# A change to a kernel

A Trainium2 kernel in raw Bass. Each change is traced through the code before it is run; then its result is given, and at the end why.

## The inputs

From the reference program:

~~~python
D_MODEL = 1024
BATCH = 1
SEQ = 1024
DEPTH = 1
HEAD_DIM = 64
N_SB_HEADS = 8
N_FOX_HEADS = 8
D_SB = N_SB_HEADS * HEAD_DIM
D_FOX = N_FOX_HEADS * HEAD_DIM
D_MIX = D_SB + D_FOX
D_IN = 3 * D_SB + 3 * D_FOX + D_MIX + N_FOX_HEADS
Q_BLOCK = 128
EPS = 1e-6
kernel_name = "hybrid_stickbreaking_fox_adaln"
_drawn_inputs = setup_inputs
def setup_inputs(seed: int = 0) -> dict:
    key = jax.random.key(seed)
    ks = jax.random.split(key, 12)
    x = jax.random.normal(ks[0], (BATCH, SEQ, D_MODEL), jnp.float32)
    c = jax.random.normal(ks[1], (BATCH, D_MODEL), jnp.float32)
    w_ada = jax.random.normal(ks[2], (DEPTH, D_MODEL, 3 * D_MODEL), jnp.float32) * (0.1 * D_MODEL ** -0.5)
    b_ada = jax.random.normal(ks[3], (DEPTH, 3 * D_MODEL), jnp.float32) * 0.02
    g_norm = 1.0 + 0.02 * jax.random.normal(ks[4], (DEPTH, D_MODEL), jnp.float32)
    w_in = jax.random.normal(ks[5], (DEPTH, D_MODEL, D_IN), jnp.float32) * (D_MODEL ** -0.5)
    b_f = (jnp.linspace(1.0, 6.0, N_FOX_HEADS, dtype=jnp.float32)[None, :]
           + 0.1 * jax.random.normal(ks[6], (DEPTH, N_FOX_HEADS), jnp.float32))
    g_grp = 1.0 + 0.02 * jax.random.normal(ks[7], (DEPTH, D_MIX), jnp.float32)
    w_out = jax.random.normal(ks[8], (DEPTH, D_MIX, D_MODEL), jnp.float32) * (D_MIX ** -0.5)
    g_final = 1.0 + 0.02 * jax.random.normal(ks[9], (D_MODEL,), jnp.float32)
    return {"x": x, "c": c, "w_ada": w_ada, "b_ada": b_ada, "g_norm": g_norm,
            "w_in": w_in, "b_f": b_f, "g_grp": g_grp, "w_out": w_out, "g_final": g_final}
def setup_inputs(seed=0):
    import zlib
    import numpy as np
    out = dict(_drawn_inputs(seed))
    spreads = {}
    factors = {'g_norm': 3.303, 'g_grp': 5.587, 'g_final': 2.848}
    for name, (base, spread) in spreads.items():
        noise = np.random.default_rng([zlib.crc32(name.encode()), seed]).standard_normal(out[name].shape)
        drawn = base * np.exp(spread * noise) if base else spread * noise
        out[name] = __import__('jax').numpy.asarray(drawn.astype(out[name].dtype))
    for name, factor in factors.items():
        out[name] = (out[name] * factor).astype(out[name].dtype)
    return out
~~~

## The kernel

This version passes the check below. Parts that the changes do not touch are left out, as marked.

~~~python
from contextlib import ExitStack
import numpy as np
import concourse.bass as bass
from concourse import mybir
def hybrid_trunk_kernel(nc, x, x_t, c, w_ada_t, const_cols, w_blocks, w_f, w_out, g_final, identity, out):
    fp32 = mybir.dt.float32
    fp32r = mybir.dt.float32r
    bf16 = mybir.dt.bfloat16
    ALU = mybir.AluOpType
    ACT = mybir.ActivationFunctionType
    P = 128
    SEQ, D = x.shape
    HD = 64
    DC = D // P
    TB = SEQ // P
    HALF = 512
    NHALF = SEQ // HALF
# ... lines 18 to 24 left out
    SCALE = HD ** -0.5
# ... lines 26 to 38 left out
    blocks = [(0, "q"), (0, "k"), (0, "v"), (-1, "f")]
    for p in range(PAIRS):
        if p + 1 < PAIRS:
            blocks += [(p + 1, "q"), (p + 1, "k"), (p, "g"), (p + 1, "v")]
        else:
# ... lines 44 to 50 stand in the diff
    k_units = [i for i, u in enumerate(units) if u[1] == "k"]
    def w_block(p, kind):
        t, j = p % 2, p // 2
        group = 6 + t if kind == "g" else 3 * t + "qkv".index(kind)
        return w_blocks[group * (N_TYPE // P) + j]
    first_pieces = [(0, 0), (0, 1), (0, 2)]
    for d in range(3, DC):
        first_pieces += [(1, d - 3), (0, d)]
    first_pieces += [(1, d) for d in range(DC - 3, DC)]
# ... lines 60 to 86 left out
    LO_UNITS = numbered([u for u in units if u[1] != "v"])
    LAST = PAIRS - 1
    Y_SPLIT = numbered([LAST - 1, LAST])
    jobs = [("w", h, m) for h in range(NHALF) for m in range(DC)]
    jobs += [("y", h, m) for m in range(LAST - 2) for h in range(NHALF)]
# ... lines 92 to 111 left out
    with ctx:
        def sb(name, shape, dt=fp32):
            return ctx.enter_context(nc.sbuf_tensor(name, shape, dt))
# ... lines 115 to 118 left out
        w_split_dram = nc.dram_tensor("w_split_scratch", (NHALF, 2, P, DC, HALF), fp32, kind="Internal").ap()
# ... lines 120 to 122 left out
        h_hi = sb("h_hi", [P, DC, SEQ], fp32r)
        w_raw = sb("w_raw", [P, DC, P])
        w_f_raw = sb("w_f_raw", [P, DC, 8])
        w_hi = sb("w_hi", [P, 2, DC, P], fp32r)
        w_lo = sb("w_lo", [P, 2, DC, P], fp32r)
        def sb_with_early(name, shape, early_shapes):
            base = (nc.sbuf_base + 31) // 32 * 32
            whole = sb(name, shape, fp32r)
# ... lines 131 to 140 left out
        h_lo, (_, x_rows) = sb_with_early("h_lo", [P, DC, SEQ], [[P, DC // 2, SEQ], [P, DC // 2, SEQ]])
# ... lines 142 to 145 left out
        work = sb("work", [P, 9, SEQ])
        U = [work[:, 0, :], work[:, 1, :]]
        R = [work[:, 2, :], work[:, 3, :]]
# ... lines 149 to 152 left out
        sq_sum = sb("sq_sum", [P, 2, SEQ])
        spare = sb("spare", [P, 2, HALF])
        gate_half = spare[:, 0, :]
        o_shift = spare[:, 1, :].rearrange("p (s n) -> p s n", s=2)
        ident = sb("ident", [P, P])
        ident_bf = sb("ident_bf", [P, P], bf16)
        mask_f = sb("mask_f", [P, 2, P])
# ... lines 160 to 166 stand in the diff
        g_grp_sb = small[:, 56:64]
# ... lines 168 to 173 stand in the diff
        rms_t = small[:, 128:144]
        ss_o = small[:, 144:160]
        b_f_sb = small[0:8, 64:65]
        row_max = small[:, 164:168]
        neg_max = small[:, 168:170]
        row_sum = small[:, 170:172]
        row_inv = small[:, 172:174]
        bf_neg = small[0:8, 174:175]
        ss_last = small[:, 175:176]
        psum = ctx.enter_context(nc.psum_tensor("psum", [P, 8, 512], fp32))
        PROJ = [psum[:, i, :] for i in range(8)]
        SCORE = [psum[:, 2, :], psum[:, 3, :], psum[:, 4, :]]
        TRANS = [psum[:, 5, :], psum[:, 6, :]]
        OUT = psum[:, 7, :]
# ... lines 188 to 202 left out
        s_ada = sem("s_ada")
        s_b1 = sem("s_b1")
        s_acol = sem("s_acol")
# ... lines 206 to 208 left out
        s_hhi = sem("s_hhi")
# ... lines 210 to 213 left out
        s_wraw = sem("s_wraw")
        s_wearly = [sem(f"s_wearly{i}") for i in range(3)]
        s_fzero = sem("s_fzero")
        s_whi = sem("s_whi")
        s_wlo = sem("s_wlo")
        s_proj = sem("s_proj")
# ... lines 220 to 269 left out
        s_finh = sem("s_finh")
        s_fin = sem("s_fin")
        s_fsq = sem("s_fsq")
        s_done = sem("s_done")
        s_xr = [sem(f"s_xr{i}") for i in range(TB)]
# ... lines 275 to 281 stand in the diff
            return x_late[:, d, :] if th else work[:, d // 2, (d % 2) * HALF:(d % 2 + 1) * HALF]
        def x_room(th, d):
            return x_late[:, d:d + 2, :] if th else work[:, d // 2, :].rearrange("p (a n) -> p a n", a=2)
        def raw_of(b):
            return (w_raw[:], w_early[:, 0], w_early[:, 1], w_f_raw[:])[b] if b < N_FIRST else w_raw[:]
        def w_parts(b):
            if b in (2, 3):
                flat = stacks[:, 1, :, :, :].rearrange("p h s (c n) -> p (h s) c n", n=P)
                return flat[:, 2 * (b - 2)], flat[:, 2 * (b - 2) + 1]
            return w_hi[:, b % 2], w_lo[:, b % 2]
# ... lines 292 to 304 left out
        w_flat = w_raw[:].rearrange("p c n -> p (c n)")
# ... lines 306 to 326 left out
        def _(sp):
            sp.dma_start(CUM[0], c[0:1, :].partition_broadcast(P)).then_inc(s_c, 16)
            def load_w(b):
                sp.wait_ge(s_wlo, 1 if b == N_FIRST else b)
                sp.dma_start(w_raw[:], w_block(*blocks[b])).then_inc(s_wraw, 16)
            def load_ada(n):
                if n == 6:
                    sp.wait_ge(s_cact, 1)
                before = ada_slot_before(n)
                if before is not None:
                    sp.wait_ge(s_ada, before + 1)
# ... lines 338 to 340 left out
            def load_x(th, j):
                sp.dma_start(x_room(th, 2 * j),
                             x_t[th, 2 * j:2 * j + 2].rearrange("c p n -> p c n")).then_inc(s_x[4 * th + j], 16)
            for j in range(4):
# ... lines 345 to 350 stand in the diff
                sp.dma_start(x_rows[:, t, :], x_tiles[4 + t]).then_inc(s_xrow[t], 16)
            for n in range(2, 6):
                load_ada(n)
            for j in range(4):
# ... lines 355 to 357 left out
            load_w(N_FIRST)
            for n in range(2 * DC, 2 * DC + LATE_SLOTS):
                load_ada(n)
            def store_gate():
                sp.wait_ge(s_gate, 1)
                sp.dma_start(gate_dram.rearrange("a (b p) -> p (a b)", p=P), a_cols,
                             allow_slow_non_contiguous=True).then_inc(s_gst, 16)
            def load_job(n):
                kind, half, m = jobs[n]
                cols = slice(half * HALF, (half + 1) * HALF)
                slot = n % 2
                if (n - 1) // DC != n // DC and kind == "w":
# ... lines 370 to 372 left out
                    sp.dma_start(gate_half, gate_dram[0:1, cols].partition_broadcast(P)).then_inc(s_grow, 16)
# ... lines 374 to 381 left out
                sp.dma_start(R[slot][:, 0:HALF], src[:, cols]).then_inc(s_jld[slot], 16)
# ... lines 383 to 420 left out
            for g in range(UNITS):
                p, i = g // STEPS, g % STEPS
                b = N_FIRST + 4 * p + i // 4 + 1
                if i % 4 == 0 and b < len(blocks):
# ... lines 425 to 479 left out
        def _(pool):
            nc.gpsimd.memset(mask_f[:], 0.0).then_inc(s_mask, 1)
            nc.gpsimd.memset(w_parts(N_FIRST - 1)[0].bitcast(fp32), 0.0).then_inc(s_fzero, 1)
            pool.wait_ge(s_mask, 1)
            nc.gpsimd.affine_select(out=mask_f[:, 0, :], in_=mask_f[:, 0, :], compare_op=ALU.is_gt, fill=MASKED,
                                    base=0, pattern=[[-1, P]], channel_multiplier=1).then_inc(s_mask, 1)
# ... lines 486 to 504 stand in the diff
                piece, hi = R[slot][:, 0:HALF], R[slot][:, HALF:2 * HALF]
                pool.wait_ge(s_jld[slot], 16 * (n // 2 + 1))
                if kind == "w":
                    pool.wait_ge(s_grow, 16 * (half + 1))
                    nc.gpsimd.tensor_tensor(piece, piece, gate_half, ALU.mult).then_inc(s_jsc, 1)
                    pool.wait_ge(s_jsc, n + 1)
                nc.gpsimd.tensor_scalar(hi.bitcast(fp32r), piece, 1.0, 1.0, ALU.mult, ALU.mult).then_inc(s_jhi, 1)
                pool.wait_ge(s_jhi, n + 1)
                nc.gpsimd.tensor_tensor(piece.bitcast(fp32r), piece, hi, ALU.subtract).then_inc(s_jlo, 1)
            def split_quarter(k):
                width = SEQ // QUARTERS
                piece, hi = gate_half[:, 0:width], gate_half[:, width:2 * width]
                pool.wait_ge(s_qld, 16 * (k + 1))
                nc.gpsimd.tensor_scalar(hi.bitcast(fp32r), piece, 1.0, 1.0, ALU.mult, ALU.mult).then_inc(s_qhi, 1)
                pool.wait_ge(s_qhi, k + 1)
                nc.gpsimd.tensor_tensor(piece.bitcast(fp32r), piece, hi, ALU.subtract).then_inc(s_qlo, 1)
            def load_y_parts(m):
# ... lines 522 to 529 left out
                elif m < 4:
                    hi, lo = y_parts(m)
                    pool.dma_start(lo, y_split_dram[m, :, 0, :]).then_inc(s_ypl[m], 16)
                    pool.dma_start(hi, y_split_dram[m, :, 1, :]).then_inc(s_ypl[m], 16)
                else:
                    pool.dma_start(stacks[:, 1, 0, 0:2, :], y_split_dram[m]).then_inc(s_ypl[m], 16)
            def load_wo(kind, half):
                rows = slice(kind * DC // 2, (kind + 1) * DC // 2)
# ... lines 538 to 545 stand in the diff
                nc.gpsimd.tensor_tensor(U[g % 2][:, 0:n - 1], U[g % 2][:, 0:n - 1], R[g % 2][:, 1:n],
                                        ALU.mult).then_inc(s_prob, 1)
            def fx_probs(g):
                n = (g % TB + 1) * P
                pool.wait_ge(s_inv, FX_UNIT[g])
                nc.gpsimd.tensor_scalar(U[g % 2][:, 0:n], U[g % 2][:, 0:n], row_inv[:, g % 2:g % 2 + 1], 1.0,
                                        ALU.mult, ALU.mult).then_inc(s_prob, 1)
            def gate_pair(p):
                pool.wait_ge(s_pvd, (p + 1) * STEPS // 2)
                pool.wait_ge(s_plo, LO_UNITS[p, "g", 1])
                nc.gpsimd.tensor_tensor(G_T, G_T, O_T, ALU.mult).then_inc(s_y, 1)
            def add_squares(p):
                pool.wait_ge(s_sqa, p + 1)
                nc.gpsimd.tensor_tensor(sq_sum[:, p % 2, :], sq_sum[:, p % 2, :], VT, ALU.add).then_inc(s_sq, 1)
            split_w(N_FIRST)
            sb_probs(0)
            sb_probs(1)
            for g in range(UNITS):
# ... lines 564 to 572 left out
                b = N_FIRST + 4 * p + i // 4 + 1
                if i % 4 == 0 and b < len(blocks):
                    split_w(b)
                before = (p, i - 1)
                if before in JOB_AT:
                    do_job(JOB_AT[before])
                if before in QUARTER_AT:
                    split_quarter(QUARTER_AT[before])
# ... lines 581 to 586 left out
                if p == LAST:
# ... lines 588 to 593 left out
                    if i == 6:
                        pool.wait_ge(s_proj, len(units))
# ... lines 596 to 603 left out
                        pool.wait_ge(s_score, S_PIECE[LAST * STEPS + TB - 1, 1])
                        load_y_parts(5)
            pool.wait_ge(s_pvd, GROUPS)
            pool.wait_ge(s_t, T_ITEM["T", UNITS - 1, 1])
            nc.gpsimd.tensor_tensor(SQUARES, O_T, O_T, ALU.mult).then_inc(s_sq, 1)
# ... lines 609 to 615 stand in the diff
            nc.scalar.activation(CUM[1], CUM[0], ACT.Sigmoid).then_inc(s_csig, 1)
            act.wait_ge(s_ones, 1)
            nc.scalar.activation(root_first, ones, ACT.Sqrt)
            def x_squares():
                for d in range(DC):
                    if d % 2 == 0:
                        act.wait_ge(s_x[d // 2], 16)
                    if d >= 2:
                        act.wait_ge(s_xadd, max(1, d - 2))
                    nc.scalar.activation(x_sq[:, d % 2, :], x_tile(0, d), ACT.Square).then_inc(s_xsq, 1)
            def row_squares(t):
                act.wait_ge(s_xrow[t], 16)
                nc.scalar.activation(x_rows[:, t, :], x_rows[:, t, :], ACT.Square,
                                     accum_out=ss_x[:, 4 + t:5 + t]).then_inc(s_ssx, 1)
            def x_roots(h):
                act.wait_ge(s_rv, h + 1)
                nc.scalar.activation(rms_s[:, 4 * h:4 * h + 4], rms_v[:, 4 * h:4 * h + 4], ACT.Sqrt).then_inc(s_rs, 1)
            def roots_down(h):
                act.wait_ge(s_rdown, h + 1)
                nc.scalar.activation(roots[:, h, :], psum[:, ROOT_BANK[h], :], ACT.Copy).then_inc(s_rall, 1)
            def split_first_w(b):
                hi = w_parts(b)[0]
                if b == 0:
                    act.wait_ge(s_wraw, 16)
                else:
                    act.wait_ge(s_wearly[b - 1], 16)
                if blocks[b][1] == "f":
# ... lines 643 to 653 stand in the diff
                st = p % 2
                cols = slice(th * HALF, (th + 1) * HALF)
                if first:
                    act.wait_ge(s_proj, u + 1)
                if kind == "k":
                    for a in range(2):
                        src = bank[a * HD:(a + 1) * HD, :]
                        if a == 0 and first or a == 1 and second:
                            nc.scalar.activation(stacks[0:HD, st, a, 1, cols], src, ACT.Copy)
                            nc.scalar.activation(stacks[HD:P, st, a, 1, cols], src,
# ... lines 664 to 667 left out
                if kind == "q":
                    nc.scalar.activation(stacks[0:HD, st, 0, 0, cols], bank[0:HD, :], ACT.Copy, scale=SCALE)
                    nc.scalar.activation(stacks[0:HD, st, 1, 0, cols], bank[HD:P, :], ACT.Copy,
                                         scale=SCALE).then_inc(s_phi, 1)
                elif kind == "v":
                    if p >= 4:
                        act.wait_ge(s_sq, squares_added(p - 2))
                    nc.scalar.activation(VT[:, cols], bank, ACT.Copy).then_inc(s_phi, 1)
                elif kind == "g":
                    if p == LAST:
                        act.wait_ge(s_wlo, len(blocks))
# ... lines 679 to 682 left out
                    nc.scalar.activation(gate_of(p)[:, cols], bank, ACT.Sigmoid).then_inc(s_phi, 1)
                else:
                    nc.scalar.activation(CUM[1][0:8, cols], bank[F_LO:F_LO + 8, :], ACT.Copy).then_inc(s_phi, 1)
            def scores_out(g):
                for j, (a, e) in enumerate(pieces(g)):
                    if is_sb(g):
# ... lines 689 to 696 left out
                        nc.scalar.activation(R[g % 2][:, a:e], bank, ACT.Sigmoid, scale=-1.0).then_inc(s_sig, 1)
                if not is_sb(g):
                    n = (g % TB + 1) * P
                    act.wait_ge(s_max, FX_UNIT[g])
                    nc.scalar.activation(U[g % 2][:, 0:n], U[g % 2][:, 0:n], ACT.Exp, bias=neg_max[:, g % 2:g % 2 + 1],
# ... lines 702 to 712 left out
            def vt_out(p, j):
                n = T_ITEM["V", p, j]
                act.wait_ge(s_t, n)
                if (p, j) == (1, 0):
                    act.wait_ge(s_ada, 3 * DC)
                bank = TRANS[(n - 1) % 2].rearrange("p (b d) -> p b d", d=P)
                for a in range(2):
                    last = nc.scalar.activation(v_stack[:, p % 2, a, 4 * j:4 * j + 4, 0:HD],
                                                bank[:, :, a * HD:(a + 1) * HD], ACT.Copy)
                last.then_inc(s_thi, 1)
# ... lines 723 to 734 left out
            def last_squares():
                assert D == 2 ** (2 * (D.bit_length() // 2))
                t = TB - 1
                for half, done, sums in ((0, s_finh, ss_x[:, t:t + 1]), (1, s_fin, ss_last)):
                    act.wait_ge(done, 1 if half == 0 else TB)
                    place = (t % 2) * D + half * HALF
                    nc.scalar.activation(pt_hi[:].rearrange("p a n -> p (a n)")[:, place:place + HALF],
                                         RES[t][:, half * HALF:(half + 1) * HALF], ACT.Square, scale=D ** -0.5,
# ... lines 743 to 745 left out
                                     ACT.Sqrt).then_inc(s_rs, 1)
            def final_square(t):
                act.wait_ge(s_fin, t + 1)
                nc.scalar.activation(pt_hi[:].rearrange("p a n -> p (a n)")[:, (t % 2) * D:(t % 2 + 1) * D], RES[t],
                                     ACT.Square, accum_out=ss_x[:, t:t + 1]).then_inc(s_fsq, 1)
# ... lines 751 to 774 stand in the diff
                act.wait_ge(s_plo, LO_UNITS[-1, "f", 1])
                nc.scalar.activation(CUM[1][0:8, :], G_T[0:8, :], ACT.Abs, bias=b_f_sb).then_inc(s_fa, 1)
                act.wait_ge(s_fa, 1)
                nc.scalar.activation(CUM[1][0:8, :], CUM[1][0:8, :], ACT.Exp, scale=-1.0).then_inc(s_fa, 1)
                act.wait_ge(s_fa, 2)
# ... lines 780 to 786 stand in the diff
                p, i = g // STEPS, g % STEPS
                u = 2 * N_FIRST + 8 * p + i // 2
                if p == LAST and i == SUMS_AT + 1:
                    act.wait_ge(s_rv, 3)
                    nc.scalar.activation(rms_s[:, 0:TB], rms_v[:, 0:TB], ACT.Sqrt).then_inc(s_rs, 1)
# ... lines 792 to 805 left out
                if i % 2 == 1 and u < len(units):
                    proj_out(u, second=False)
                if i % 2 == 0 and 2 * N_FIRST < u < len(units) + 1:
# ... lines 809 to 825 left out
        def _(dve):
            refined = [0]
            def inverse_root(y, v, s, t, number):
# ... lines 829 to 832 left out
                nc.vector.tensor_tensor(t, y, y, ALU.mult).then_inc(s_rn, 1)
                dve.wait_ge(s_rn, steps + 2)
                nc.vector.tensor_tensor(t, t, v, ALU.mult).then_inc(s_rn, 1)
                dve.wait_ge(s_rn, steps + 3)
                nc.vector.tensor_scalar(t, t, -0.5, 1.5, ALU.mult, ALU.add).then_inc(s_rn, 1)
                dve.wait_ge(s_rn, steps + 4)
                nc.vector.tensor_tensor(y, y, t, ALU.mult).then_inc(s_rn, 1)
                dve.wait_ge(s_rn, steps + 5)
                refined[0] += 5
            def mean_square(v, ss, n):
                nc.vector.tensor_scalar(v, ss, 1.0 / n, EPS, ALU.mult, ALU.add).then_inc(s_rv, 1)
            def x_roots(h):
                if h == 0:
                    dve.wait_ge(s_xsum, 1)
                    mean_square(rms_v[:, 0:4], psum[:, SUM_BANK, 0:4], D)
                else:
                    dve.wait_ge(s_ssx, 4)
                    mean_square(rms_v[:, 4:8], ss_x[:, 4:8], D)
                dve.wait_ge(s_rv, h + 1)
                inverse_root(rms_y[:, 4 * h:4 * h + 4], rms_v[:, 4 * h:4 * h + 4], rms_s[:, 4 * h:4 * h + 4],
                             rms_t[:, 4 * h:4 * h + 4], h + 1)
                for t in range(4):
                    last = nc.vector.tensor_scalar(root_diag[:, 1 - h, t * P:(t + 1) * P], ident[:],
                                                   rms_y[:, 4 * h + t:4 * h + t + 1], None, ALU.mult)
                last.then_inc(s_diag, 1)
# ... lines 858 to 864 left out
            nc.vector.tensor_tensor(CUM[0], CUM[0], CUM[1], ALU.mult).then_inc(s_cact, 1)
            dve.wait_ge(s_cact, 1)
            def ada_column(n):
                stage = ada_stage(n)
                dve.wait_ge(s_wa[ada_slot(n)], 16 * ada_loads(n))
                col = ada_column_of(n)
# ... lines 871 to 886 stand in the diff
                dve.wait_ge(s_x[4 * th + d // 2], 16)
                dve.wait_ge(s_acol, d + 1)
                if n >= 2:
                    dve.wait_ge(s_hlo, n - 1)
                nc.vector.scalar_tensor_tensor(out=spare[:, n % 2, :], in0=x_tile(th, d), scalar=a_cols[:, d:d + 1],
                                               in1=roots[:, th, :], op0=ALU.mult, op1=ALU.mult).then_inc(s_xscaled, 1)
            def h_lo_piece(n):
# ... lines 894 to 900 stand in the diff
                p, kind, th = units[u]
                bank = PROJ[proj_bank(u)]
                st = p % 2
                cols = slice(th * HALF, (th + 1) * HALF)
                if kind == "v":
                    return
                if kind == "k":
                    for a in range(2):
                        if a == 0 and first or a == 1 and second:
# ... lines 910 to 913 left out
                            for half in range(2):
                                last = nc.vector.tensor_tensor(
                                    stacks[half * HD:(half + 1) * HD, st, a, 2, cols], bank[a * HD:(a + 1) * HD, :],
                                    stacks[0:HD, st, a, 1, cols].bitcast(fp32), ALU.subtract)
                            if a == 1:
                                last.then_inc(s_plo, 1)
# ... lines 920 to 923 left out
                if kind == "q":
                    for a in range(2):
                        last = nc.vector.scalar_tensor_tensor(
                            out=stacks[HD:P, st, a, 0, cols], in0=bank[a * HD:(a + 1) * HD, :], scalar=SCALE,
                            in1=stacks[0:HD, st, a, 0, cols].bitcast(fp32), op0=ALU.mult, op1=ALU.subtract)
                    last.then_inc(s_plo, 1)
                elif kind == "g":
                    gate = gate_of(p)[:, cols]
                    nc.vector.scalar_tensor_tensor(out=gate, in0=bank, scalar=g_grp_sb[:, p_col(p):p_col(p) + 1],
                                                   in1=gate, op0=ALU.mult, op1=ALU.mult).then_inc(s_plo, 1)
                else:
                    nc.vector.tensor_tensor(G_T[0:8, cols], bank[0:8, :], CUM[1][0:8, cols],
                                            ALU.add).then_inc(s_plo, 1)
            def p_col(p):
                return (p % 2) * (PAIRS // 2) + p // 2
            def scores_out(g):
                n = (g % TB + 1) * P
                if is_sb(g):
                    dve.wait_ge(s_sig, SB_PIECE[g, len(pieces(g)) - 1])
                    nc.vector.tensor_tensor_scan(R[g % 2][:, 0:n][:, ::-1], R[g % 2][:, 0:n][:, ::-1],
                                                 R[g % 2][:, 0:n][:, ::-1], 1.0, ALU.mult,
# ... lines 945 to 953 left out
                for j, (a, e) in enumerate(pieces(g)):
                    dve.wait_ge(s_score, S_PIECE[g, j])
                    nc.vector.tensor_tensor_reduce(
                        out=U[slot][:, a:e], in0=SCORE[(S_PIECE[g, j] - 1) % 3][:, 0:e - a],
                        in1=CUM[unit(g)[1]][:, a:e], scale=1.0, scalar=LOWEST, op0=ALU.add, op1=ALU.max,
# ... lines 959 to 965 left out
            def values_out(q):
# ... lines 967 to 972 left out
                nc.vector.tensor_tensor(O_T[a * HD:(a + 1) * HD, qb * P:(qb + 2) * P], OUT[0:HD, 0:2 * P],
                                        o_shift[a * HD:(a + 1) * HD, q % 2, :], ALU.add).then_inc(s_pvd, 1)
            def vt_out(p, j):
# ... lines 976 to 978 left out
                for a in range(2):
                    last = nc.vector.tensor_tensor(v_stack[:, p % 2, a, 4 * j:4 * j + 4, HD:P],
                                                   bank[:, :, a * HD:(a + 1) * HD],
                                                   v_stack[:, p % 2, a, 4 * j:4 * j + 4, 0:HD].bitcast(fp32),
                                                   ALU.subtract)
                last.then_inc(s_tfree, 1)
            def squares_out(p):
# ... lines 986 to 989 left out
                cols = slice((p % 2) * TB, (p % 2 + 1) * TB)
                nc.vector.tensor_tensor(ss_o[:, cols], TRANS[(n - 1) % 2][:, 0:TB], ss_o[:, cols],
                                        ALU.add).then_inc(s_tfree, 1)
            def pt_out(g):
                for j, (a, e) in enumerate(tgroups(g)):
# ... lines 995 to 998 left out
                    nc.vector.tensor_tensor(pt_lo[:, a:e, q0:q0 + P], bank, pt_hi[:, a:e, q0:q0 + P].bitcast(fp32),
                                            ALU.subtract).then_inc(s_tfree, 1)
            def sb_part_out(n):
# ... lines 1002 to 1006 left out
                nc.vector.scalar_tensor_tensor(out=half, in0=PROJ[n % 2], scalar=rms_y[:, t:t + 1], in1=half,
                                               op0=ALU.mult, op1=ALU.add).then_inc(s_osb, 1)
            def forget_sums():
                nc.vector.tensor_scalar(bf_neg, b_f_sb, -1.0, None, ALU.mult).then_inc(s_f, 1)
                dve.wait_ge(s_f, 1)
                dve.wait_ge(s_fa, 1)
                nc.vector.tensor_scalar(G_T[0:8, :], G_T[0:8, :], -1.0, bf_neg, ALU.mult, ALU.add).then_inc(s_f, 1)
# ... lines 1014 to 1017 left out
                nc.vector.tensor_tensor_scan(CUM[0][0:8, :], G_T[0:8, :], CUM[1][0:8, :], 0.0, ALU.add,
                                             ALU.add).then_inc(s_f, 1)
            def split_y(m, source):
                hi, lo = y_parts(m)
                n = Y_SPLIT[m]
                nc.vector.tensor_copy(hi, source).then_inc(s_yhi, 1)
                dve.wait_ge(s_yhi, n)
                nc.vector.tensor_tensor(lo, source, hi.bitcast(fp32), ALU.subtract).then_inc(s_ylo, 1)
# ... lines 1026 to 1032 stand in the diff
                    dve.wait_ge(s_xadd, d - 1)
                nc.vector.tensor_tensor(root_diag[:, 0, :], x_sq[:, 0, :] if d == 1 else root_diag[:, 0, :],
# ... lines 1035 to 1055 stand in the diff
                p, i = g // STEPS, g % STEPS
                if g + 1 < UNITS and not is_sb(g + 1):
                    inverse_sum(g + 1)
                u = 2 * N_FIRST + 8 * p + i // 2
                if p == LAST and i > SB_FROM:
# ... lines 1061 to 1070 left out
                if p == 0 and i == GATE_FROM + DC:
                    dve.wait_ge(s_ada, 3 * DC)
                    nc.vector.scalar_tensor_tensor(out=a_cols[:], in0=ada[:, 2 * DC:3 * DC], scalar=1.0,
                                                   in1=b_ada_sb[:, 2 * DC:3 * DC], op0=ALU.add,
                                                   op1=ALU.add).then_inc(s_gate, 1)
# ... lines 1076 to 1090 left out
                if i % 2 == 1 and u < len(units):
                    proj_out(u, second=False)
                if i % 2 == 0 and 2 * N_FIRST < u < len(units) + 1:
# ... lines 1094 to 1097 left out
            nc.vector.tensor_tensor(GATE_LAST, GATE_LAST, O_T, ALU.mult).then_inc(s_y, 1)
# ... lines 1099 to 1105 left out
            def add_parts(t):
# ... lines 1107 to 1113 left out
                if t == TB - 1:
                    for half, in_psum, done in ((0, s_oph, s_finh), (1, s_op, s_fin)):
                        dve.wait_ge(in_psum, 1 if half == 0 else TB)
                        nc.vector.scalar_tensor_tensor(out=tile[:, half, :], in0=psum[:, 2 * (t % 4) + half, :],
                                                       scalar=rms_y[:, TB + t:TB + t + 1], in1=tile[:, half, :],
                                                       op0=ALU.mult, op1=ALU.add).then_inc(done, 1)
                    return
                nc.vector.scalar_tensor_tensor(out=tile, in0=psum[:, 2 * (t % 4):2 * (t % 4) + 2, :],
                                               scalar=rms_y[:, TB + t:TB + t + 1], in1=tile, op0=ALU.mult,
                                               op1=ALU.add).then_inc(s_fin, 1)
            def mean_of_tile(t):
                if t == TB - 1:
                    dve.wait_ge(s_fsq, TB + 1)
                    nc.vector.scalar_tensor_tensor(out=row_max[:, t % 2:t % 2 + 1], in0=ss_x[:, t:t + 1], scalar=EPS,
                                                   in1=ss_last, op0=ALU.add, op1=ALU.add).then_inc(s_rv, 1)
# ... lines 1129 to 1131 left out
            def final_norm(t):
# ... lines 1133 to 1135 left out
                for cols in [slice(0, D)] if t < TB - 1 else [slice(0, HALF), slice(HALF, D)]:
                    nc.vector.scalar_tensor_tensor(out=RES[t][:, cols], in0=RES[t][:, cols],
                                                   scalar=row_inv[:, slot:slot + 1], in1=CUM[1][:, cols],
                                                   op0=ALU.mult, op1=ALU.mult).then_inc(s_done, 1)
# ... lines 1140 to 1148 left out
        def _(pe):
            pe.wait_ge(s_id, 16)
            def sum_x_squares():
                pe.wait_ge(s_xadd, DC - 1)
                for t in range(4):
                    last = nc.tensor.matmul(psum[:, SUM_BANK, t:t + 1], root_diag[:, 0, t * P:(t + 1) * P], ones,
                                            start=True, stop=True)
                last.then_inc(s_xsum, 1)
            def spread_roots(th):
                pe.wait_ge(s_diag, th + 1)
                nc.tensor.matmul(psum[:, ROOT_BANK[th], :], ones_square[:], root_diag[:, 1 - th, :], start=True,
                                 stop=True).then_inc(s_rdown, 1)
            def first_piece(n):
                th, d = first_pieces[n]
                cols = slice(th * HALF, (th + 1) * HALF)
# ... lines 1164 to 1173 stand in the diff
                    nc.tensor.matmul(bank, hi, h_hi[:, d, cols], start=(d == 0), stop=False)
                    if blocks[b][1] != "f":
                        nc.tensor.matmul(bank, lo, h_hi[:, d, cols], start=False, stop=False)
                    if d == DC - 1:
                        pe.wait_ge(s_hlo, n + 1)
                        nc.tensor.matmul(bank, hi, h_lo[:, d, cols], start=False, stop=True).then_inc(s_proj, 1)
# ... lines 1180 to 1187 stand in the diff
                b = block_no[p, kind]
                bank = PROJ[proj_bank(u)]
                cols = slice(th * HALF, (th + 1) * HALF)
                if first == 0:
                    pe.wait_ge(s_wlo, b + 1)
                    earlier = [v for v in range(u) if proj_bank(v) == proj_bank(u)]
                    if earlier:
                        before = units[earlier[-1]]
                        if before[1] == "v":
                            pe.wait_ge(s_phi, earlier[-1] + 1)
                        else:
                            pe.wait_ge(s_plo, LO_UNITS[before])
                for c_ in range(first, last_chunk):
                    hi, lo = (w[:, c_, :] for w in w_parts(b))
                    nc.tensor.matmul(bank, hi, h_hi[:, c_, cols], start=(c_ == 0), stop=False)
                    nc.tensor.matmul(bank, hi, h_lo[:, c_, cols], start=False, stop=False)
                    last = nc.tensor.matmul(bank, lo, h_hi[:, c_, cols], start=False, stop=(c_ == DC - 1))
                if last_chunk == DC:
                    last.then_inc(s_proj, 1)
            def scores(g):
# ... lines 1208 to 1211 left out
                if g == 2:
                    pe.wait_ge(s_phi, unit_no[0, "v", 0] + 1)
                if g == 4 or g % STEPS == 0 and g > 0:
                    pe.wait_ge(s_plo, LO_UNITS[p, "k", 1])
                for j, (c0, c1) in enumerate(pieces(g)):
                    n = S_PIECE[g, j]
                    bank = SCORE[(n - 1) % 3]
                    if n > 3:
                        before = piece_list[n - 4]
                        if is_sb(before[0]):
                            pe.wait_ge(s_sig, SB_PIECE[before])
                        else:
                            pe.wait_ge(s_logit, FX_PIECE[before])
                    diagonal = c1 == (qb + 1) * P
                    nc.tensor.matmul(bank[:, 0:c1 - c0], q, stacks[:, p % 2, a, 1, c0:c1], start=True, stop=False)
                    last = nc.tensor.matmul(bank[:, 0:c1 - c0], q, stacks[:, p % 2, a, 2, c0:c1], start=False,
                                            stop=not diagonal)
                    if diagonal:
                        last = nc.tensor.matmul(bank[:, c1 - c0 - P:c1 - c0], ident_bf[:],
                                                mask_bf[:, 0 if is_sb(g) else 1, :], start=False, stop=True)
                    last.then_inc(s_score, 1)
# ... lines 1233 to 1237 left out
            def transpose_v(p, j):
                pe.wait_ge(s_phi, unit_no[p, "v", j] + 1)
# ... lines 1240 to 1242 left out
                for k in range(4):
                    last = nc.tensor.transpose(bank[:, k * P:(k + 1) * P],
                                               VT[:, (4 * j + k) * P:(4 * j + k + 1) * P], ident[:])
                last.then_inc(s_t, 1)
            def transpose_probs(g):
# ... lines 1248 to 1250 left out
                for j, (a, e) in enumerate(tgroups(g)):
                    bank = next_bank(("T", g, j))
                    for k in range(a, e):
                        last = nc.tensor.transpose(bank[:, (k - a) * P:(k - a + 1) * P],
                                                   U[g % 2][:, k * P:(k + 1) * P], ident[:])
                    last.then_inc(s_t, 1)
            def sum_squares(p):
# ... lines 1258 to 1260 left out
                for t in range(TB):
                    last = nc.tensor.matmul(bank[:, t:t + 1], squares[:, t * P:(t + 1) * P], ones, start=True, stop=True)
                last.then_inc(s_t, 1)
            def values(q):
# ... lines 1265 to 1267 left out
                if q == 0:
                    pe.wait_ge(s_phi, unit_no[0, "v", 1] + 1)
                if q >= 1:
                    pe.wait_ge(s_pvd, q)
                for k in range(qb + 2):
                    c0 = 0 if k <= qb else P
                    for n, src in enumerate((pt_hi, pt_lo)):
                        last = nc.tensor.matmul(OUT[:, c0:2 * P], v_stack[:, p % 2, a, k, :], src[:, k, c0:2 * P],
                                                start=(k == 0 and n == 0), stop=(k == qb + 1 and n == 1))
                last.then_inc(s_pv, 1)
            def out_products(bank, kind, t, half, pairs):
                for j in pairs:
                    m = kind * (PAIRS // 2) + j
                    hi, lo = y_parts(2 * j + kind)
                    yh, yl = hi[:, t * P:(t + 1) * P], lo[:, t * P:(t + 1) * P]
                    cols = slice(half * HALF, (half + 1) * HALF)
                    for k, (y_, w_) in enumerate(((yh, h_hi), (yh, h_lo), (yl, h_hi))):
                        last = nc.tensor.matmul(psum[:, bank, :], y_, w_[:, m, cols], start=(j == 0 and k == 0),
                                                stop=(j == PAIRS // 2 - 1 and k == 2))
                return last
# ... lines 1288 to 1301 left out
            def fx_part(t, pairs):
# ... lines 1303 to 1314 left out
                for half in range(2):
                    last = out_products(2 * (t % 4) + half, 1, t, half, pairs)
                    if t == TB - 1 and half == 0:
                        last.then_inc(s_oph, 1)
                if pairs[-1] == PAIRS // 2 - 1:
                    last.then_inc(s_op, 1)
# ... lines 1321 to 1331 left out
            for g in range(UNITS):
                p, i = g // STEPS, g % STEPS
                u = 2 * N_FIRST + 8 * p + i // 2
                if 0 < g and u < len(units) and (p + 1 < PAIRS or i < 4):
# ... lines 1336 to 1363 left out
def kernel(x, c, w_ada, b_ada, g_norm, w_in, b_f, g_grp, w_out, g_final):
    import concourse.bacc as bacc
    from concourse.bass_utils import run_bass_kernel_spmd
    def columns(v):
        return np.ascontiguousarray(np.asarray(v).reshape(-1, 128).T)
# ... lines 1369 to 1378 left out
    consts = np.ascontiguousarray(np.concatenate([columns(b_ada), columns(g_norm), columns(g_grp), b_f_rows], 1))
# ... lines 1380 to 1398 left out
~~~

## The check

Each version is built for the chip and then run in the instruction-level simulator with its race detector on. The run must end, and the outputs must be finite and agree with the reference within bounds. A version can fail by a data race, a semaphore race, a deadlock, NaN or inf, wrong values, a read of memory that it has not written, or a refusal by the build. The simulator fills memory that was never written with NaN and refuses most reads of bytes that still belong to an earlier tile.

## Change 1, to the kernel above

~~~diff
--- before.py
+++ after.py
@@ -44,7 +44,8 @@
             blocks += [(p, "g")]
     N_FIRST = 4
     F_LO = 32
-    units = [(p, kind, h) for h in range(NHALF) for p, kind in blocks[:N_FIRST]]
+    units = [(p, kind, 0) for p, kind in blocks[:N_FIRST]]
+    units += [(p, kind, 1) for p, kind in (blocks[0], blocks[3], blocks[1], blocks[2])]
     units += [(p, kind, h) for p, kind in blocks[N_FIRST:] for h in range(NHALF)]
     block_no = {b: i for i, b in enumerate(blocks)}
     unit_no = {u: i for i, u in enumerate(units)}
@@ -160,7 +161,7 @@
         mask_bf = sb("mask_bf", [P, 2, P], bf16)
         ones_square = sb("ones", [P, P])
         ones = ones_square[:, 0:1]
-        small = sb("small", [P, 192])
+        small = sb("small", [P, 200])
         ada = small[:, 0:24]
         b_ada_sb = small[:, 24:48]
         g_norm_sb = small[:, 48:56]
@@ -168,6 +169,7 @@
         a_cols = small[:, 176:184]
         root_first = small[:, 184:185]
         ss_x = small[:, 72:80]
+        shift = small[:, 192:200]
         rms_v = small[:, 80:96]
         rms_s = small[:, 96:112]
         rms_y = small[:, 112:128]
@@ -275,7 +277,7 @@
         s_store = [sem(f"s_store{i}") for i in range(TB)]
         block = ctx.enter_context(nc.Block())
         def proj_bank(u):
-            return (2, 3, 4, 5, 0, 1, 7, 6)[u] if u < 2 * N_FIRST else u % 2
+            return (2, 3, 4, 5, 0, 6, 1, 7)[u] if u < 2 * N_FIRST else u % 2
         SUM_BANK = 0
         ROOT_BANK = (1, 6)
         def x_tile(th, d):
@@ -345,6 +347,7 @@
                 load_x(0, j)
             for n in range(2):
                 load_ada(n)
+            sp.dma_start(w_raw[:], w_block(0, "q")).then_inc(s_wraw, 16)
             sp.dma_start(w_early[:, 0], w_block(0, "k")).then_inc(s_wearly[0], 16)
             sp.dma_start(w_early[:, 1], w_block(0, "v")).then_inc(s_wearly[1], 16)
             for t in range(4):
@@ -486,19 +489,13 @@
             nc.gpsimd.affine_select(out=mask_f[:, 1, :], in_=mask_f[:, 1, :], compare_op=ALU.is_ge, fill=MASKED,
                                     base=0, pattern=[[-1, P]], channel_multiplier=1).then_inc(s_mask, 1)
             def split_w(b):
-                if b >= N_FIRST:
-                    before = b - N_FIRST if b < N_FIRST + 2 else b - 2
-                    pool.wait_ge(s_proj, unit_no[blocks[before] + (1,)] + 1)
+                before = b - N_FIRST if b < N_FIRST + 2 else b - 2
+                pool.wait_ge(s_proj, unit_no[blocks[before] + (1,)] + 1)
                 hi, lo = w_parts(b)
-                if b >= N_FIRST:
-                    pool.wait_ge(s_wraw, 16 * (b - N_FIRST + 2))
-                    nc.gpsimd.tensor_scalar(hi, w_raw[:], 1.0, 1.0, ALU.mult, ALU.mult).then_inc(s_whi, 1)
+                pool.wait_ge(s_wraw, 16 * (b - N_FIRST + 2))
+                nc.gpsimd.tensor_scalar(hi, w_raw[:], 1.0, 1.0, ALU.mult, ALU.mult).then_inc(s_whi, 1)
                 pool.wait_ge(s_whi, b + 1)
-                if blocks[b][1] == "f":
-                    nc.gpsimd.tensor_tensor(hi[:, :, F_LO:F_LO + 8], raw_of(b), hi[:, :, 0:8].bitcast(fp32),
-                                            ALU.subtract).then_inc(s_wlo, 1)
-                    return
-                nc.gpsimd.tensor_tensor(lo, raw_of(b), hi.bitcast(fp32), ALU.subtract).then_inc(s_wlo, 1)
+                nc.gpsimd.tensor_tensor(lo, w_raw[:], hi.bitcast(fp32), ALU.subtract).then_inc(s_wlo, 1)
             def do_job(n):
                 kind, half, m = jobs[n]
                 slot = n % 2
@@ -538,8 +535,6 @@
                 cols = slice(half * HALF, (half + 1) * HALF)
                 pool.dma_start(h_lo[:, rows, cols], w_split_dram[half, 0, :, rows, :]).then_inc(s_wol[2 * kind + half], 16)
                 pool.dma_start(h_hi[:, rows, cols], w_split_dram[half, 1, :, rows, :]).then_inc(s_wol[2 * kind + half], 16)
-            for b in range(N_FIRST):
-                split_w(b)
             def sb_probs(g):
                 n = (g % TB + 1) * P
                 pool.wait_ge(s_scan, SB_UNIT[g])
@@ -609,7 +604,6 @@
         @block.scalar
         def _(act):
             act.dma_start(ident[:], identity).then_inc(s_id, 16)
-            act.dma_start(w_raw[:], w_block(0, "q")).then_inc(s_wraw, 16)
             act.dma_start(small[:, 24:65], const_cols).then_inc(s_const, 16)
             act.dma_start(w_f_raw[:], w_f).then_inc(s_wearly[2], 16)
             act.wait_ge(s_c, 16)
@@ -643,11 +637,19 @@
                     act.wait_ge(s_fzero, 1)
                     hi = hi[:, :, 0:8]
                 nc.scalar.activation(hi, raw_of(b), ACT.Copy).then_inc(s_whi, 1)
+            def norm_columns(d):
+                act.wait_ge(s_b1, 1)
+                act.wait_ge(s_ada, 2 * d + 2)
+                nc.scalar.activation(shift[:, d:d + 1], ada[:, d:d + 1], ACT.Identity, bias=b_ada_sb[:, d:d + 1])
+                nc.scalar.activation(a_cols[:, d:d + 1], ada[:, DC + d:DC + d + 1], ACT.Identity,
+                                     bias=b_ada_sb[:, DC + d:DC + d + 1],
+                                     scale=g_norm_sb[:, d:d + 1]).then_inc(s_acol, 1)
             def h_piece(n):
                 th, d = first_pieces[n]
                 act.wait_ge(s_xscaled, n + 1)
+                act.wait_ge(s_acol, d + 1)
                 nc.scalar.activation(h_hi[:, d, th * HALF:(th + 1) * HALF], spare[:, n % 2, :], ACT.Identity,
-                                     bias=ada[:, d:d + 1]).then_inc(s_hhi, 1)
+                                     bias=shift[:, d:d + 1]).then_inc(s_hhi, 1)
             def proj_out(u, first=True, second=True):
                 p, kind, th = units[u]
                 bank = PROJ[proj_bank(u)]
@@ -751,24 +753,28 @@
                 act.wait_ge(s_rv, 5 + t)
                 nc.scalar.activation(row_sum[:, t % 2:t % 2 + 1], row_max[:, t % 2:t % 2 + 1],
                                      ACT.Sqrt).then_inc(s_rs, 1)
+            x_squares()
+            norm_columns(0)
+            x_roots(0)
             split_first_w(0)
-            x_squares()
             split_first_w(1)
-            x_roots(0)
+            roots_down(0)
             split_first_w(2)
-            row_squares(0)
-            row_squares(1)
-            roots_down(0)
             split_first_w(3)
+            norm_columns(1)
             for n in range(2 * DC):
-                if n == 1:
-                    row_squares(2)
-                    row_squares(3)
-                if n == 2:
-                    x_roots(1)
                 if first_pieces[n] == (1, 0):
                     roots_down(1)
                 h_piece(n)
+                if n == 0:
+                    row_squares(0)
+                    row_squares(1)
+                    row_squares(2)
+                    row_squares(3)
+                if n == 1:
+                    x_roots(1)
+                if n + 2 < 2 * DC and first_pieces[n + 2][0] == 0:
+                    norm_columns(first_pieces[n + 2][1])
             for u in range(N_FIRST):
                 proj_out(u)
             def forget_sums():
@@ -780,7 +786,7 @@
                 nc.scalar.activation(CUM[1][0:8, :], CUM[1][0:8, :], ACT.Ln, bias=1.0).then_inc(s_fa, 1)
             scores_out(0)
             scores_out(1)
-            for u in (4, 7, 5, 6):
+            for u in range(N_FIRST, 2 * N_FIRST):
                 proj_out(u)
             vt_out(0, 0)
             for g in range(UNITS):
@@ -871,16 +877,17 @@
                 nc.vector.tensor_tensor_reduce(out=stage, in0=stage, in1=CUM[0], scale=1.0, scalar=0.0,
                                                op0=ALU.mult, op1=ALU.add,
                                                accum_out=ada[:, col:col + 1]).then_inc(s_ada, 1)
-            def norm_columns(d):
-                dve.wait_ge(s_ada, 2 * d + 2)
-                nc.vector.tensor_tensor(ada[:, d:d + 1], ada[:, d:d + 1], b_ada_sb[:, d:d + 1], ALU.add)
-                nc.vector.scalar_tensor_tensor(out=a_cols[:, d:d + 1], in0=ada[:, DC + d:DC + d + 1],
-                                               scalar=b_ada_sb[:, DC + d:DC + d + 1], in1=g_norm_sb[:, d:d + 1],
-                                               op0=ALU.add, op1=ALU.mult).then_inc(s_acol, 1)
             dve.wait_ge(s_const, 16)
-            nc.vector.tensor_scalar(b_ada_sb[:, DC:2 * DC], b_ada_sb[:, DC:2 * DC], 1.0, None,
-                                    ALU.add).then_inc(s_b1, 1)
-            dve.wait_ge(s_b1, 1)
+            nc.vector.scalar_tensor_tensor(out=b_ada_sb[:, DC:2 * DC], in0=b_ada_sb[:, DC:2 * DC], scalar=1.0,
+                                           in1=g_norm_sb, op0=ALU.add, op1=ALU.mult).then_inc(s_b1, 1)
+            def split_first_w(b):
+                hi, lo = w_parts(b)
+                dve.wait_ge(s_whi, b + 1)
+                if blocks[b][1] == "f":
+                    nc.vector.tensor_tensor(hi[:, :, F_LO:F_LO + 8], raw_of(b), hi[:, :, 0:8].bitcast(fp32),
+                                            ALU.subtract).then_inc(s_wlo, 1)
+                    return
+                nc.vector.tensor_tensor(lo, raw_of(b), hi.bitcast(fp32), ALU.subtract).then_inc(s_wlo, 1)
             def scale_x(n):
                 th, d = first_pieces[n]
                 dve.wait_ge(s_rall, th + 1)
@@ -894,7 +901,7 @@
                 th, d = first_pieces[n]
                 dve.wait_ge(s_hhi, n + 1)
                 cols = slice(th * HALF, (th + 1) * HALF)
-                nc.vector.scalar_tensor_tensor(out=h_lo[:, d, cols], in0=spare[:, n % 2, :], scalar=ada[:, d:d + 1],
+                nc.vector.scalar_tensor_tensor(out=h_lo[:, d, cols], in0=spare[:, n % 2, :], scalar=shift[:, d:d + 1],
                                                in1=h_hi[:, d, cols].bitcast(fp32), op0=ALU.add,
                                                op1=ALU.subtract).then_inc(s_hlo, 1)
             def proj_out(u, first=True, second=True):
@@ -1026,7 +1033,6 @@
             def columns(d):
                 ada_column(2 * d)
                 ada_column(2 * d + 1)
-                norm_columns(d)
             for d in range(1, DC):
                 dve.wait_ge(s_xsq, d + 1)
                 if d >= 2:
@@ -1035,21 +1041,29 @@
                                         x_sq[:, d % 2, :], ALU.add).then_inc(s_xadd, 1)
             columns(0)
             x_roots(0)
+            split_first_w(0)
+            split_first_w(1)
+            scale_x(0)
             columns(1)
-            scale_x(0)
-            for n in range(2 * DC):
+            scale_x(1)
+            h_lo_piece(0)
+            split_first_w(2)
+            split_first_w(3)
+            columns(2)
+            scale_x(2)
+            h_lo_piece(1)
+            x_roots(1)
+            for n in range(2, 2 * DC):
                 if n + 1 < 2 * DC:
                     scale_x(n + 1)
                 h_lo_piece(n)
-                if n == 0:
-                    x_roots(1)
                 if n + 2 < 2 * DC and first_pieces[n + 2][0] == 0:
                     columns(first_pieces[n + 2][1])
             for u in (0, 1, 3):
                 proj_out(u)
             scores_out(0)
             scores_out(1)
-            for u in (4, 7, 5):
+            for u in range(N_FIRST, 2 * N_FIRST):
                 proj_out(u)
             vt_out(0, 0)
             for g in range(UNITS):
@@ -1164,10 +1178,9 @@
                 pe.wait_ge(s_hhi, n + 1)
                 if (th, d) == (1, 0):
                     pe.wait_ge(s_rall, 2)
-                last = None
-                for b in range(N_FIRST):
-                    u = N_FIRST * th + b
-                    bank = PROJ[proj_bank(u)]
+                order = [block_no[units[u][0:2]] for u in range(N_FIRST * th, N_FIRST * (th + 1))]
+                for b in order:
+                    bank = PROJ[proj_bank(unit_no[blocks[b] + (th,)])]
                     if n == 0:
                         pe.wait_ge(s_wlo, b + 1)
                     hi, lo = (w[:, d, :] for w in w_parts(b))
@@ -1180,8 +1193,8 @@
                 if d == DC - 1:
                     return
                 pe.wait_ge(s_hlo, n + 1)
-                for b in range(N_FIRST):
-                    bank = PROJ[proj_bank(N_FIRST * th + b)]
+                for b in order:
+                    bank = PROJ[proj_bank(unit_no[blocks[b] + (th,)])]
                     nc.tensor.matmul(bank, w_parts(b)[0][:, d, :], h_lo[:, d, cols], start=False, stop=False)
             def proj(u, first, last_chunk):
                 p, kind, th = units[u]
~~~

### Trace

1. Hunks in order.
 - `units`: the half-1 order becomes q, f, k, v.
 - `small` grows from 192 to 200 columns; `shift = small[:, 192:200]` is new.
 - `proj_bank` becomes (2,3,4,5,0,6,1,7) for the first eight units.
 - The first `w_raw` load moves from the ACT queue to the SP queue, after `load_ada(0..1)`.
 - Pool `split_w` keeps only b >= 4, and Pool's loop over the first four blocks goes.
 - ACT gains `norm_columns` (`s_b1`, `s_ada`, `s_acol`), `h_piece` uses `shift`, and the ACT prologue is reordered.
 - ACT and DVE take `proj_out` over units 4..7 in order.
 - DVE loses `norm_columns`, folds `g_norm` into `b_ada_sb`, gains `split_first_w` (`s_whi`, `s_wlo`), and its prologue is reordered.
 - PE walks the blocks by `order`.

2. Units and banks. units[4..7] are (0,q,1), (-1,f,1), (0,k,1), (0,v,1), on banks 0, 6, 1, 7. Each block keeps the bank it had. On PE, `order` for th=1 is blocks 0, 3, 1, 2, so the four `s_proj` increments at d=7 meet units 4, 5, 6, 7 in turn. `unit_no` and `LO_UNITS` follow: q1=4, f1=5, k1=6, which is DVE's order too, with v returning at `if kind == "v": return`. `act.wait_ge(s_plo, LO_UNITS[-1, "f", 1])` becomes 5, and the fifth increment is f's second half. This closes.

3. Weight splits moved to DVE: can two engines' increments of `s_wlo` be confused? DVE gives 1..4. Pool's first is `split_w(4)`, after `pool.wait_ge(s_proj, 5)`. PE reaches that only after `pe.wait_ge(s_wlo, b + 1)` for b=3, that is 4. The two sources are therefore ordered. Pool's `split_w(5)` waits for `s_proj` 7, which is block k's second half, so `w_hi[:, 1]` is free by then.

4. Block f on DVE writes `hi[:, :, 32:40]` over Pool's memset. ACT waits for `s_fzero` before the fourth `s_whi` increment, and DVE waits for `s_whi` 4, so the memset precedes. `w_raw` is overwritten by `load_w(4)` after `s_wlo` 1; that increment follows both ACT's hi read (through `s_whi`) and DVE's own read. The two DVE inputs start at partition 0, so the quadrant warning of the Trainium skill's VectorE page does not apply.

5. `norm_columns` arithmetic. DVE computes b' = (b+1)*g in `b_ada_sb[:, DC:2*DC]`; ACT computes ada*g + b', which equals (ada + b + 1)*g. `shift` is ada + b. Both are written before `s_acol`, and `h_piece` waits for `s_acol` d+1. `g_norm_sb`, columns 48..55, lies in the 24:65 constant load covered by `s_const`. The scale and bias are [P,1] operands, which the ScalarE page allows. `shift` overlaps no printed slice of `small`.

6. Prologue of ACT against DVE, first trips.
 - `x_squares` against the `s_xadd` loop is as before, now without a weight wait in front.
 - DVE `columns(0)` makes `s_ada` 2. ACT `norm_columns(0)` waits for 2 and makes `s_acol` 1.
 - DVE `x_roots(0)` needs ACT's Sqrt, which needs `s_rv` 1; DVE has given it.
 - ACT splits 0 and 1, then runs `roots_down(0)`, making `s_rall` 1. DVE splits 0 and 1, then `scale_x(0)` needs `s_rall` 1 and `s_acol` 1.
 - DVE `columns(1)` makes `s_ada` 4. ACT, past splits 2 and 3, runs `norm_columns(1)`, making `s_acol` 2. DVE `scale_x(1)` passes.

7. ACT trip n=0: `h_piece(0)`, four `row_squares`, then first_pieces[2] = (0,2), so `norm_columns(2)` waits for `s_ada` 6. DVE meanwhile runs `h_lo_piece(0)`, splits 2 and 3, `columns(2)`, and `s_ada` is 6. `s_acol` becomes 3 and `scale_x(2)` passes with `s_hlo` 1.
 ACT trip n=1: `h_piece(1)`, then `x_roots(1)` waits for `s_rv` 2. DVE does `h_lo_piece(1)`, then `x_roots(1)` with `s_ssx` 4, and gives it. first_pieces[3] = (1,0) has th=1, so ACT takes no columns here.

8. Next trip: can ACT and DVE wait on each other? The list is index 3 = (1,0), index 4 = (0,3), from `first_pieces += [(1, d - 3), (0, d)]` at d=3.
 - ACT n=2: `first_pieces[2]` is (0,2), so `roots_down(1)` is not called. `h_piece(2)` passes on `s_xscaled` 3. Then `first_pieces[n + 2][0] == 0` holds for index 4, so `norm_columns(3)` runs `act.wait_ge(s_ada, 2 * d + 2)`, that is 8.
 - DVE n=2, first statement: `scale_x(3)`, th=1, runs `dve.wait_ge(s_rall, th + 1)`, that is 2.
 - `s_ada` stands at 6 after columns 0, 1, 2. Values 7 and 8 come from `columns(3)`, the last statement of the same DVE trip, behind `scale_x(3)` and `h_lo_piece(2)`.
 - `s_rall` stands at 1. Its second increment is in `roots_down(1)`, called on ACT only at n=3, behind `norm_columns(3)`.

9. Test for an escape. `s_rall` is incremented in the printed code only by `roots_down`, and `s_ada` only by `ada_column` on DVE. PE does produce `s_rdown` 2 once `root_diag` is ready, but ACT never gets to use it. Each engine has one in-order instruction stream, so neither can step past its wait. In the old code DVE computed the columns itself and ACT at n=2 waited for no `s_ada`, so ACT reached `roots_down(1)` freely; the moved `norm_columns` adds the missing edge of the cycle. The suspicion holds: ACT waits for `s_ada` 8, DVE waits for `s_rall` 2.

10. Remaining places. `row_squares` now follows `h_piece(0)`, but `x_rows` covers h_lo chunks 4..7, first overwritten at n=6, after DVE's `s_ssx` 4. PE at piece 3 waits for `s_hhi` 4 and stops as well. SP's `load_w(4)` wait for `s_wlo` 1 is satisfied.

11. Weighing. Reordered units, banks, splits and norm arithmetic all close. The ACT/DVE cycle at trip n=2 uses fixed counts and does not depend on timing, so it should arise on every schedule, before any output is written. The forecast is a hang.

Verdict before the run: it deadlocks (chance of passing: 3 in 100).

### Result

The version deadlocked.

~~~text
DeadlockException: Deadlock detected!
simulate(): machine quiescent with 16 timeline(s) still parked — deadlock:
  Core 0: DVE waits for ACT, ACT waits for DVE.
  Core 0: DVE is stuck at I-2743 (EventSemaphore, just before kernel.py:898): s_rall (Sem119) is 1 and must be >= 2. ACT I-1114 (Activation, kernel.py:629) would add 1, but comes 2 instructions after I-1111, where ACT is stuck.
  Core 0: ACT is stuck at I-1111 (Activation, kernel.py:643): s_ada (Sem133) is 6 and must be >= 8. DVE I-9290 (ISA, kernel.py:877) would add 1, but comes 5 instructions after I-2743, where DVE is stuck; 17 more instructions would add to it.
  Core 0: SP is stuck at I-97 (DMACopy, kernel.py:342): s_ada (Sem133) is 6 and must be >= 7. DVE I-9290 (ISA, 
~~~

## Trying a fix

Step 8 found this fault: DVE's stop at `s_rall` 1 of 2 is `scale_x(3)`, ACT's at `s_ada` 6 of 8 is `norm_columns(3)`. SP's wait for `s_ada` 7 follows. `roots_down(1)` must precede `norm_columns(3)` on ACT.

~~~diff
--- before.py
+++ after.py
@@ -764,6 +764,4 @@
             norm_columns(1)
             for n in range(2 * DC):
-                if first_pieces[n] == (1, 0):
-                    roots_down(1)
                 h_piece(n)
                 if n == 0:
@@ -774,4 +772,6 @@
                 if n == 1:
                     x_roots(1)
+                if n + 1 < 2 * DC and first_pieces[n + 1] == (1, 0):
+                    roots_down(1)
                 if n + 2 < 2 * DC and first_pieces[n + 2][0] == 0:
                     norm_columns(first_pieces[n + 2][1])
~~~

At n=2 ACT now raises `s_rall` to 2 before waiting for `s_ada` 8, so DVE passes `scale_x(3)` and reaches `columns(3)`. Later columns need no further root. The order against `h_piece(2)` and `h_piece(3)` is unchanged. PE likely spreads the second roots before needing `s_hlo` 3, as the passing kernel also required. Left-out bank waits, with the renumbered units, could still hide a race, but the printed counts close, so a pass is likely. Chance of passing: 86 in 100.

The patched version passed the check.

The run confirms that the cycle is gone and that no second fault shows; it did not run on a chip. The patch cures the fault and keeps every part of the change. It gives up only freedom on ACT: `norm_columns(3)` now stands behind `roots_down(1)` and its wait. Placing `columns(3)` ahead of `scale_x(3)` on DVE is another place by the code. The call of `spread_roots(1)` on PE stands in left-out lines, which the change does not touch. That it comes before PE's wait for `s_hlo` 3 follows from the pass of the first kernel, where DVE also ran `scale_x(3)`, with its wait for `s_rall` 2, before `h_lo_piece(2)`.

## Why change 1 failed

The deciding rule comes from the code and the message: an engine cannot pass its own parked wait, and here the supplier of each wait stood behind the other. Before the change `norm_columns` ran on DVE, so ACT waited for no `s_ada` inside this loop and reached `roots_down(1)` freely. A chip would hang too, since the Trainium skill's page on debugging hangs lists unsatisfiable semaphore waits as a cause.

The trace in hindsight. Step 8 decided it, and step 9 rightly found no escape.

Step 10 is false in "PE at piece 3 waits for `s_hhi` 4 and stops". PE halts earlier, at piece 2: `h_piece(2)` has made `s_hhi` 3, but `pe.wait_ge(s_hlo, n + 1)` asks for 3 while only `h_lo_piece(0)` and `h_lo_piece(1)` have run, so `s_hlo` is 2. This follows from the code; the printed message does not reach PE.

The message shows SP parked at an `s_ada` wait for 7. The lines that would place that load before or after `load_w(4)` are left out, so whether SP reached the `load_w(4)` wait of step 10 stays open; its condition, `s_wlo` 1, is met. The pass of the patched version supports the closings of steps 2 to 5 in the simulator.

To carry over. When work moves from one engine to another inside interleaved loops, list for each trip the new wait and the statement that satisfies it, and check that the supplier does not sit behind a wait on something the waiting engine issues later. Do this especially at the trip where the piece list first switches halves.
